# A change to a kernel

A Trainium2 kernel in raw Bass. Each change is traced through the code before it is run; then its result is given, and at the end why.

## The inputs

From the reference program:

~~~python
D_MODEL = 1024
BATCH = 1
SEQ = 2048
DEPTH = 1
DEC_BATCH = 8
DEC_SEQ = 4
PAST_LEN = 2048
PAGE_SIZE = 128
W_GROUP = D_MODEL // 4
D_MIX = 4 * W_GROUP
N_HEADS = 4
HEAD_DIM = W_GROUP // N_HEADS
N_IN_COLS = 9 * W_GROUP
CONV_A = 4
CONV_B = 3
RGLRU_C = 8.0
POOL_WINDOWS = (2, 4, 8, 16)
POOL_BUF = max(POOL_WINDOWS) - 1
POOL_GROUP = W_GROUP // len(POOL_WINDOWS)
D_FF = 4 * D_MODEL
Q_BLOCK = 128
SB_BIAS_INIT = -7.0
ALPHA = (2.0 * DEPTH) ** 0.25
BETA = (8.0 * DEPTH) ** -0.25
LN_EPS = 1e-5
kernel_name = "hybrid_parallel_heads_decode_step"
~~~

The reference program's inputs, by name, type and shape:

~~~text
x_prompt: float32 [1, 2048, 1024]
x_sample: float32 [8, 4, 1024]
cache_k: float32 [1, 160, 128, 4, 64]
cache_v: float32 [1, 160, 128, 4, 64]
state_rglru_h: float32 [1, 8, 256]
state_conv_a: float32 [1, 8, 3, 256]
state_conv_b: float32 [1, 8, 2, 256]
state_pool: float32 [1, 8, 15, 256]
page_table: int32 [8, 16]
ln_in_g: float32 [1024]
ln_in_b: float32 [1024]
w_in: float32 [1, 1024, 2304]
conv_a_w: float32 [1, 4, 256]
conv_a_b: float32 [1, 256]
lru_wa: float32 [1, 4, 64, 64]
lru_ba: float32 [1, 256]
lru_wx: float32 [1, 4, 64, 64]
lru_bx: float32 [1, 256]
lru_lambda: float32 [1, 256]
conv_b_w: float32 [1, 3, 256]
sb_bias: float32 [1, 4]
pool_w: float32 [1, 4, 64, 64]
pool_scale: float32 [1, 256]
w_out: float32 [1, 1024, 1024]
ln1_g: float32 [1, 1024]
ln1_b: float32 [1, 1024]
w_ff1: float32 [1, 1024, 4096]
w_ff2: float32 [1, 4096, 1024]
ln2_g: float32 [1, 1024]
ln2_b: float32 [1, 1024]
~~~

## The kernel

This version passes the check below. Parts that the changes do not touch are left out, as marked.

~~~python
from contextlib import ExitStack, contextmanager
import numpy as np
import concourse.bass as bass
from concourse import mybir
F32 = mybir.dt.float32
F32R = mybir.dt.float32r
I32 = mybir.dt.int32
ACT = mybir.ActivationFunctionType
ALU = mybir.AluOpType
P = 128
D = 1024
KT = D // P
# ... lines 13 to 16 left out
BLK = 416
NB = TOK // BLK
ROW = 104
NR = BLK // ROW
NC_IN = 18
FT = 32
HF = FT // 2
NN = 8
D1 = 4
PRO = KT + NN
SA_, SB_ = 0, HF - NN
SC_ = SB_ + HF
SD_ = SC_ + HF
SE_ = SD_ + D1
SD2 = SE_ + KT
SN_ = SD2 + HF - D1
STEPS = SN_ + NN
LAST = STEPS - KT - NN
TOTAL = PRO + (NB - 1) * STEPS + LAST
HD = 64
NH = 4
PAGE = 128
NPG = 16
PAST = NPG * PAGE
RING = 4
QT = SEQ // P
AHEAD = 2
# ... lines 44 to 49 stand in the diff
WINDOWS = (2, 4, 8, 16)
XA, GA, XB, GB, GC, Q, K, V, XP = range(9)
ORDER = [(g, c) for g in (XA, GA, XB, GC, GB, XP, K, V, Q) for c in (0, 1)]
AT = {gc: n for n, gc in enumerate(ORDER)}
K0 = AT[K, 0]
PCW, PCB, PBA, PBX, PLAM, PBW, PSC, PINV, NPV = 0, 4, 5, 6, 7, 8, 11, 12, 13
SO_H, SO_A, SO_B, SO_P = 0, 1 + DECB, 1 + DECB + BUFA * (1 + DECB), 1 + DECB + (BUFA + BUFB) * (1 + DECB)
SO_N = (1 + DECB) * (1 + BUFA + BUFB + BUFP)
NATB = NR * NB
XFB = NB * KT // 2
CONST_ALL = 16 * 18
def ext_of(tile, halo):
    a = SEQ + halo
    return tile[:, a:a + DECB * (halo + DECT)].rearrange("p (b t) -> p b t", b=DECB)
def new_of(tile):
    return tile[:, SEQ:TOK].rearrange("p (b t) -> p b t", b=DECB)
def ext_at(tile, halo):
    a = LASTW + halo
    return tile[:, a:a + DECB * (halo + DECT)].rearrange("p (b t) -> p b t", b=DECB)
def tile_of(t, k):
    return t[:, bass.ds(k, 1), :].rearrange("p o t -> p (o t)")
def rev(ap):
    return ap[:, ::-1]
def base_of(b):
# ... lines 74 to 104 left out
CH = SEQ // CHW
# ... lines 106 to 144 left out
def p_slot(p):
    return p if p < GRP else SLOT_OF.get(p, p % 2)
def last_p_step(p):
    return P_AT[p, NB - 1] if (p, NB - 1) in P_AT else P_AT[p, NB - 2]
def freed_by(p):
    return FREED.get(p, p - 2)
def p_taus(j, half):
    tau = 2 * (j - 78) + 1 + half
    return [tau] if 0 <= tau < ALONE else []
V_AT_STEP = {78: 0, 81: 1, 83: 2}
V_AT_SLOT = {24: 3, 40: 4, 60: 5, 80: 6, 110: 7}
def v_made(h, a):
    return 2 * a + h // 2
def v_tiles_done(tau):
    return len(V_AT_STEP) + len([t for t in V_AT_SLOT if t < tau])
TOPS = [t for t in range(N_UNITS) if SETS[t // 4][0] == SETS[t // 4][2]]
def last_bank(half, m):
    if half == 0:
        return (N_P + N_STEPS - 3 + m) % 3
    return last_bank(0, m - 1) if m else 3
def unit(t):
    v, i = divmod(t, 4)
    c, h, a = SETS[v]
    return v, i, CHW if a < c else (i + 1) * P, a == c
def build(nc, x_all, w_all, pvec, lnp, rows2, gates_a, gates_x, poolw, sbh, sbr, masks, ident_d, ck, cv, ptab,
          st_h, st_a, st_b, st_p, y_out, kv_out, so_out):
    ctx = ExitStack()
# ... lines 172 to 177 stand in the diff
        x1_d = nc.dram_tensor("x1_scratch", (KT, P, TOK), F32, kind="Internal").ap()
        vt_d = nc.dram_tensor("v_scratch", (CH, 2, P, 2, 4 * P), F32, kind="Internal").ap()
        y_d = nc.dram_tensor("mixed_scratch", (KT, P, TOK), F32, kind="Internal").ap()
# ... lines 181 to 188 stand in the diff
        hs = sb("hs", [P, 2, DECB])
        bias_h = sb("bias_h", [P, NH + 1])
        nbias_h = sb("nbias_h", [P, NH + 1])
        bn = sb("bn", [P, 4, 2, 6])
        mv = sb("mv", [P, 4, 2])
        var = sb("var", [P, 4])
        std = sb("std", [P, 4])
        rstd = sb("rstd", [P, 4])
        nmr = sb("nmr", [P, 4])
        gsel = sb("gsel", [P, 2, 3, P])
        lam = sb("lam", [P, 2, 8])
# ... lines 200 to 213 stand in the diff
                ax = sb("a_x", [P, 2, LASTW + BUFA + DECB * (BUFA + DECT)], F32, f)
                ag = sb("a_gate", [P, 2, BLK], F32, f)
                axc = sb("a_conv", [P, 2, BLK], F32, f)
                ar = sb("a_r", [P, BLK], F32, f)
                ai = sb("a_i", [P, BLK], F32, f)
                aq = sb("a_root", [P, BLK], F32, f)
                at = sb("a_t", [P, BLK], F32, f)
                ah_ = sb("a_state", [P, 2, BLK], F32, f)
                bx = sb("b_x", [P, BUFB + BLK], F32, f)
                bc = sb("b_c", [P, BUFB + BLK], F32, f)
                bg = sb("b_gate", [P, BLK], F32, f)
                bu = sb("b_u", [P, LASTW + BUFB + DECB * (BUFB + DECT)], F32, f)
                bo = sb("b_out", [P, BLK], F32, f)
                dx = sb("d_x", [P, 2, LASTW + BUFP + DECB * (BUFP + DECT)], F32, f)
                d1 = sb("d_sum_a", [P, LASTW + BUFP + DECB * (BUFP + DECT)], F32, f)
                d2 = sb("d_sum_b", [P, LASTW + BUFP + DECB * (BUFP + DECT)], F32, f)
# ... lines 230 to 236 stand in the diff
        def x_hi(b):
            return xearly[:, b, 0, :, :] if b < 2 else xlate[:, b - 2, 0, :, :]
        def x_lo(b):
            return xearly[:, b, 1, :, :] if b < 2 else xlate[:, b - 2, 1, :, :]
        def x_full(b, k, n=1):
            t = xf2 if b < NB - 1 and k >= 4 else xf
            return t[:, k % 4:k % 4 + n, :] if n > 1 else t[:, k % 4, :]
        def x_rows(b):
            return rows_b if b % 2 else rows_a
# ... lines 246 to 258 stand in the diff
            hh = sb("h_hi", [P, KT, BLK], F32R, e)
            hl = sb("h_lo", [P, KT, BLK], F32R, e)
            hf = sb("h_full", [P, 2, BLK], F32, e)
            ptb = sb("ptb", [1, DECB * NPG], I32, e)
            sb("behind_ptb", [P, 2 * BLK - P], F32, e)
            with ExitStack() as e4:
                khl = sb("k_hi_lo", [P, 2, 2, CHW], F32R, e4)
                vmk = sb("v_made", [P, 2, 4, P], F32R, e4)
                vhl = sb("v_hi_lo", [P, 4, P], F32R, e4)
# ... lines 268 to 274 stand in the diff
                sS = sb("s_sample", [P, PAST + SMP], F32, e4)
                kqs = sb("qkv_sample", [P, 6, SMP], F32, e4)
                knw = sb("k_new_hi_lo", [P, 2, 2, SMP], F32R, e4)
                vnw = sb("v_new_hi_lo", [SMP, 2, 2 * P], F32R, e4)
                wnw = sb("w_new_hi_lo", [SMP, DECB, 32], F32R, e4)
                sel = sb("row_pairs", [P, 2, 4, 8], F32, e4)
# ... lines 281 to 295 stand in the diff
            ytm = sb("y_low_part", [HD, CHW], F32, e)
            ych = sb("y_head", [HD, CHW], F32, e)
            with ExitStack() as e3:
                nat3 = sb("nat3", [P, NR, D], F32, e3)
            with ExitStack() as e3:
                pg = sb("pages", [P, RING, 4 * 2 * P], F32, e3)
# ... lines 302 to 310 stand in the diff
        s_xin, s_t1st = [sem("xin_in_a"), sem("xin_in_b")], [sem(f"x1_stored{n}") for n in range(4)]
        s_ve, s_std, s_nmr = sem("var_made"), sem("std_made"), sem("nmr_made")
        s_nat, s_natv = sem("tile_normalised"), sem("tile_normalised_by_vector")
        s_root = sem("root_tried")
        s_xr0 = [sem(f"first_rows_in{n}") for n in range(NR)]
        s_bt = sem("back_transposed")
        s_xh, s_xl = sem("x_hi_made"), sem("x_lo_made")
        s_pst, s_ev1 = sem("proj_step_done"), sem("proj_evacuated")
        s_stg = [sem(f"stage_stored{n}") for n in range(STG)]
        s_act, s_dve = sem("act_own"), sem("dve_own")
        s_ain = [sem("a_inputs_in0"), sem("a_inputs_in1")]
        s_bin = sem("b_inputs_in")
        s_din = [sem("d_inputs_in0"), sem("d_inputs_in1")]
        s_hin = sem("lru_states_in")
        s_mzero = sem("gate_weights_zeroed")
        s_axc, s_agp, s_agev, s_aact, s_amade = sem("a_conv_made"), sem("a_gates_done"), sem("a_gates_evacuated"), sem("a_act_done"), sem("ya_made")
        s_bmade = sem("yb_made")
        s_dmean, s_dgp, s_dev = sem("d_mean_made"), sem("d_product_done"), sem("yd_made")
        s_mst = [sem("ya_stored"), sem("yb_stored"), sem("yd_stored")]
        s_lam = sem("lambda_step")
        s_sodone = sem("states_collected")
        s_bm = sem("bmask_made")
        s_pt = sem("page_table_in")
        s_kqs = sem("sample_qkv_in")
# ... lines 335 to 344 left out
        s_kin2, s_khi, s_klo = sem("k_in"), sem("k_hi_made"), sem("k_lo_made")
# ... lines 346 to 378 left out
        def page_loads(eng, u):
# ... lines 380 to 382 left out
            ids = [eng.value_load(ptb[0:1, b * NPG + c * 4 + g:b * NPG + c * 4 + g + 1], min_val=0, max_val=cv.shape[0] - 1)
# ... lines 384 to 386 left out
            for g, page in enumerate(ids):
                eng.dma_start(pg[:, u % RING, g * 2 * P:(g + 1) * 2 * P], src[bass.ds(page, 1)].rearrange("o p n -> p (o n)")).then_inc(
# ... lines 389 to 408 left out
        block = ctx.enter_context(nc.Block())
        @block.sync
        def _(sp):
# ... lines 412 to 415 left out
            def load_raw(p):
                if p >= 2:
                    sp.wait_ge(s_wl, p - 1)
                sp.dma_start(raw[:, p % 2, :], w_all[AT[PORD[p]] if p < NC_IN else p]).then_inc(s_raw[p % 2], 16)
# ... lines 420 to 475 left out
            def load_weights(n):
                sp.wait_ge(s_wl, n + (NC_IN - 1))
                sp.dma_start(raw[:, n % 2, :], w_all[tile_at(n)]).then_inc(s_raw[n % 2], 16)
            def stored(g, half, c):
                if c < 2:
                    for d in range(c * CHW // BLK, (c * CHW + CHW - 1) // BLK + 1):
                        j = P_AT[P_OF[g, half], d]
                        sp.wait_ge(s_stg[j % STG], 16 * (j // STG + 1))
            def load_q(w):
                c, h = divmod(w, NH)
                stored(Q, h // 2, c)
                rows = proj_d[AT[Q, h // 2], HD * (h % 2):HD * (h % 2) + HD, c * CHW:(c + 1) * CHW]
# ... lines 488 to 491 left out
            def load_k(v):
                c, h, a = SETS[v]
                stored(K, h // 2, a)
                rows = kv_out[h // 2, HD * (h % 2):HD * (h % 2) + HD, a * CHW:(a + 1) * CHW]
# ... lines 496 to 499 left out
            def load_v_rows(m):
# ... lines 501 to 507 left out
                sp.dma_start(rows, kv_out[2 + pair, :, a * CHW:(a + 1) * CHW]).then_inc(s_vin2, 16)
# ... lines 509 to 518 left out
            def attention(tau):
# ... lines 520 to 529 left out
                if tau % 4 == 3 and (tau - 7) // 4 in FINAL:
# ... lines 531 to 533 left out
                    sp.dma_start(y_d[4 + h // 2, HD * (h % 2):HD * (h % 2) + HD, c * CHW:(c + 1) * CHW], ych[:, :]).then_inc(s_yc_st, 16)
# ... lines 535 to 642 left out
        def _(pe):
            def turn_back(b, k):
                if k == 0:
                    pe.wait_ge(s_nat, NR * (b + 1))
                    pe.wait_ge(s_natv, 2 * (b + 1))
                if k >= 4 or b:
                    pe.wait_ge(s_xfd if k % 2 else s_xfa, b * 4 + (k - 4) // 2 + 1)
                for j in range(NR):
                    ins = pe.transpose(PS[:, 4 + k % 4, j * ROW:(j + 1) * ROW], x_rows(b)[0:ROW, j, k * P:(k + 1) * P],
                                       ident[0:ROW, 0:ROW])
                ins.then_inc(s_bt, 1)
            def project(j, amid=(), turned=()):
                p, b = P_STEPS[j]
                pe.wait_ge(s_wl, p + 1)
                if j >= 3:
                    pe.wait_ge(s_ev1, j - 2)
                out = PS[:, j % 3, 0:BLK]
                for k in range(KT):
                    if p == 0:
                        pe.wait_ge(s_xl, b * KT + k + 1)
                    if k == KT // 2:
                        if j in V_AT_STEP:
                            turn_v(V_AT_STEP[j])
                        for tau in amid:
# ... lines 667 to 673 stand in the diff
                ins.then_inc(s_pst, 1)
            pe.wait_ge(s_const, 32)
            for k in range(KT):
                turn_back(0, k)
            for b in range(NB):
                for p in range(GRP):
                    if 0 < b < NB - 1 and p >= 2:
                        for k in range(4 * p - 8, 4 * p - 4):
                            turn_back(b + 1, k)
                    if b == 0 and p == 3:
                        for k in range(4):
                            turn_back(1, k)
                    project(b * GRP + p, turned=range(4, KT) if b == 0 and p == 3 else ())
            def a_gates(n):
                pe.wait_ge(s_axc, n + 1)
                for what in (0, 1):
                    if n:
                        pe.wait_ge(s_agev, 2 * n - 1 + what)
                    pe.matmul(PS[:, 6 + what, 0:BLK], gsel[:, n // NB, what, :], axc[:, n % 2, :], start=True, stop=True).then_inc(s_agp, 1)
            def d_product(n):
                pe.wait_ge(s_dmean, n + 1)
                if n:
                    pe.wait_ge(s_dev, n)
# ... lines 697 to 724 left out
            def weigh(v):
# ... lines 726 to 730 left out
                for j in range(4):
                    first = j * P if a == c else 0
                    pe.matmul(PS[:, 3, first:CHW], vhl[:, j, :], wth[:, j, first:CHW], start=(a == c and j == 0), stop=False)
                    ins = pe.matmul(PS[:, 3, first:CHW], vhl[:, j, :], wtl[:, j, first:CHW], start=False, stop=(a == 0 and j == 3))
# ... lines 735 to 748 left out
            def q_window(b, hp):
                return qw[:, (2 * b + hp) * P:(2 * b + hp + 1) * P]
# ... lines 751 to 776 left out
            def sample_scores(u):
# ... lines 778 to 781 left out
                for hp in range(2):
                    for part in range(2):
                        ins = pe.matmul(PS[:, 3, :], q_window(b, hp), ghl[:, u % 2, part, hp * CHW:(hp + 1) * CHW],
# ... lines 785 to 849 left out
            def dense(n, groups=range(KT)):
                kind, b, q, i = step_at(n)
                if 0 in groups:
                    pe.wait_ge(s_wl, n + (NC_IN + 1))
                    if n >= 3:
                        free_bank(n - 3)
                    else:
                        pe.wait_ge(s_ev1, N_P - 2 + n)
                order = KORD if kind == "out" or (kind == "up" and q == 3 and i == KT - 1) else range(KT)
                mh_, ml_ = (hh, hl) if kind == "down" else (ah, al)
                if kind == "late":
                    mh_, ml_ = x_hi(NB - 1), x_lo(NB - 1)
                out = PS[:, (N_P + n) % 3, 0:BLK]
                for g in groups:
                    k = order[g]
                    if b == 3 and n >= base_of(3) and g == 4:
                        sample(n - base_of(3), 1)
                    if n == KT and g == 2:
                        pe.wait_ge(s_oev, KT)
                        second_half(xr, 0)
                    if n == KT + 1 and g == 4:
                        norm1_back(0, range(4))
                    if i == 0:
                        if kind == "down":
                            pe.wait_ge(s_hl, b * FT + q * KT + k + 1)
                        elif kind == "up" and q == 0:
# ... lines 876 to 882 stand in the diff
                    if kind == "up" and q == 3 and i == KT - 1 and b < NB - 1 and g in (1, 3, 5):
                        ins.then_inc(s_afree, 1)
                if KT - 1 in groups:
                    ins.then_inc(s_step, 1)
            def last_tiles(half):
                for m in range(3):
                    n = N_STEPS - 3 + m
                    if half == 0:
                        pe.wait_ge(s_wl, n + (NC_IN + 1))
                        free_bank(n - 3)
                    cols = slice(2 * ROW * half, 2 * ROW * half + 2 * ROW)
                    if half and m:
                        pe.wait_ge(s_hev, m)
                    out = PS[:, last_bank(half, m), cols]
                    for k in range(KT):
# ... lines 898 to 904 stand in the diff
                    ins.then_inc(s_hstep, 1)
            def forward(src, e, j, lnb):
                for k in range(KT):
                    bank = 4 + 2 * (j % 2) + k // 4
                    ins = pe.transpose(PS[0:ROW, bank, (k % 4) * P:(k % 4 + 1) * P], src[:, k, j * ROW:(j + 1) * ROW], ident[:, :])
                ins.then_inc(s_ft, 1)
            def first_half(src):
                for j in range(NR):
                    for k in range(4):
                        ins = pe.transpose(PS[0:ROW, 4 + j, k * P:(k + 1) * P], src[:, k, j * ROW:(j + 1) * ROW], ident[:, :])
                    ins.then_inc(s_fh, 1)
            def second_half(src, done, js=range(NR)):
                for j in js:
                    pe.wait_ge(s_fc, done + j + 1)
                    for k in range(4):
                        ins = pe.transpose(PS[0:ROW, 4 + j, k * P:(k + 1) * P], src[:, 4 + k, j * ROW:(j + 1) * ROW], ident[:, :])
                    ins.then_inc(s_ft, 1)
            def norm1_row(b, j):
                if j == 0:
                    pe.wait_ge(s_oev, (b + 1) * KT)
                    if b == NB - 1:
                        pe.wait_ge(s_yse, 4)
                if j >= 2:
# ... lines 928 to 982 left out
                        norm2_row(b - 1, ROWS2.index(r))
                    if b >= 1 and r == 8:
                        pe.wait_ge(s_row, b * NR)
                    if b == 3:
                        sample(r, 0)
                if n in SLOT_AT:
                    attention(SLOT_AT[n])
                if n == 0:
                    for groups in (range(6), range(6, KT)):
                        for m in range(3):
                            dense(m, groups)
                elif 2 < n < N_STEPS - 3:
                    dense(n)
            last_tiles(0)
            last_tiles(1)
            pe.wait_ge(s_hev, 6)
            second_half(acc, NR, (2, 3))
        @block.scalar
        def _(act):
            own = Tally(act, s_act)
            def split_hi(p):
                act.wait_ge(s_raw[p % 2], 16 * (p // 2 + 1))
                if p >= 4:
# ... lines 1006 to 1012 stand in the diff
                act.wait_ge(s_ve, b + 1)
                act.activation(std[0:ROW, :], var[0:ROW, :], ACT.Sqrt).then_inc(s_std, 1)
            def block_norm(b):
                act.wait_ge(s_nmr, b + 1)
                for j in (0, 2):
                    row = x_rows(b)[0:ROW, j, :]
                    act.activation(row, row, ACT.Identity, bias=nmr[0:ROW, j:j + 1], scale=rstd[0:ROW, j:j + 1]).then_inc(s_nat, 2)
            def block_back(b, ks):
                for k in ks:
                    if k % 2 == 0:
                        act.wait_ge(s_bt, b * KT + k + 1)
                        place_free(act, s_xl, b, k)
                        act.activation(x_full(b, k), PS[:, 4 + k % 4, 0:BLK], ACT.Identity, bias=ln_gb[:, 1, k:k + 1],
                                       scale=ln_gb[:, 0, k:k + 1]).then_inc(s_xfa, 1)
                        wait_apart(act, s_xfa, b * 4 + k // 2 + 1)
                    else:
                        act.wait_ge(s_xfd, b * 4 + k // 2 + 1)
                    act.activation(x_hi(b)[:, k, :], x_full(b, k), ACT.Copy).then_inc(s_xh, 1)
            def put_out(j):
                act.wait_ge(s_pst, j + 1)
                if j >= STG:
                    act.wait_ge(s_stg[j % STG], 16 * (j // STG))
                act.activation(stage[:, j % STG, :], PS[:, j % 3, 0:BLK], ACT.Copy).then_inc(s_ev1, 1)
# ... lines 1036 to 1077 left out
            def d_act(n):
# ... lines 1079 to 1081 left out
                act.activation(d6[:, :], PS[:, 5, 0:BLK], ACT.Copy, bias=0.0, scale=pv[:, n // NB, PSC:PSC + 1]).then_inc(s_dev, 1)
            def round_q(w):
# ... lines 1084 to 1086 left out
                act.activation(qs[:, w % 2, :], qst[:, :], ACT.Copy).then_inc(s_qhi, 1)
            def round_k(v):
# ... lines 1089 to 1091 left out
                act.activation(khl[:, v % 2, 0, :], kst[:, :], ACT.Copy).then_inc(s_khi, 1)
            def round_v(m):
                act.wait_ge(s_vtr, m + 1)
                act.activation(vmk[:, :, :, 0:HD], PS[:, 4, :].rearrange("p (j h d) -> p h j d", h=2, d=HD), ACT.Copy).then_inc(s_vhi, 1)
# ... lines 1096 to 1108 left out
            def round_w(t):
# ... lines 1110 to 1113 left out
                nj = w // P
                act.activation(wth[:, 0:nj, i * P:(i + 1) * P], PS[:, 5 + 2 * (t % 2), 0:w].rearrange("p (j q) -> p j q", q=P),
                               ACT.Copy).then_inc(s_wth, 1)
            def low_part(w):
                act.wait_ge(s_av, FINAL[w] + 1)
                if w:
                    act.wait_ge(s_yc, w)
                act.activation(ytm[:, :], PS[HD:P, 3, :], ACT.Copy).then_inc(s_ylow, 1)
            def attention(tau):
                if 2 <= tau < N_UNITS + 2:
                    round_w(tau - 2)
                if tau < N_UNITS:
                    sigmoids(tau)
                if tau % 4 == 1 and (tau + 3) // 4 in FIRST:
                    round_q(FIRST.index((tau + 3) // 4))
                if tau % 4 == 2 and (tau + 2) // 4 < N_SETS:
                    round_k((tau + 2) // 4)
                if tau in V_AT_SLOT:
                    round_v(V_AT_SLOT[tau])
                if tau % 4 == 2 and (tau - 6) // 4 in FINAL:
                    low_part(FINAL.index((tau - 6) // 4))
            def hi_ahead(n):
                if n >= N_STEPS:
                    return
# ... lines 1138 to 1144 stand in the diff
                act.wait_ge(s_step, n + 1)
                if f >= 2:
                    act.wait_ge(s_hl, f - 1)
                if f == 0:
                    act.wait_ge(s_late, 32)
                act.activation(hf[:, f % 2, :], PS[:, (N_P + n) % 3, 0:BLK], ACT.Relu).then_inc(s_r, 1)
                wait_apart(act, s_r, f + 1)
                act.activation(hf[:, f % 2, :], hf[:, f % 2, :], ACT.Square).then_inc(s_hf, 1)
                wait_apart(act, s_hf, f + 1)
                act.activation(hh[:, i, :], hf[:, f % 2, :], ACT.Copy).then_inc(s_hh, 1)
            def late_out(i):
                act.wait_ge(s_step, KT + i + 1)
                act.activation(stage[:, i, :], PS[:, (N_P + KT + i) % 3, 0:BLK], ACT.Copy).then_inc(s_lev, 1)
            def split_y(b, g):
                k = KORD[2 * g]
                act.wait_ge(s_yin2 if k == 4 else s_yin, 16 * (b + 1) if k == 4 else 32 * (b + 1))
                if b:
                    if g < 3:
                        act.wait_ge(s_afree, (b - 1) * 3 + g + 1)
                    else:
                        act.wait_ge(s_step, base_of(b - 1) + 56)
                act.activation(ah[:, k:k + 2, :], yin[:, k:k + 2, :], ACT.Copy).then_inc(s_yh, 1)
            def row_std(e):
# ... lines 1168 to 1177 left out
            def half_copies(done):
                for j in range(NR):
                    act.wait_ge(s_fh, done + j + 1)
                    act.activation(nat3[0:ROW, j, 0:512], PS[0:ROW, 4 + j, :], ACT.Copy).then_inc(s_fc, 1)
# ... lines 1182 to 1193 left out
            def norm1_back(b, ks):
                for k in ks:
# ... lines 1196 to 1202 left out
                    act.activation(ah[:, k, :], xr[:, k, :], ACT.Copy).then_inc(s_xh, 1)
            def norm2_std(b, j):
                row_std(NR * min(2 * b + 2, 2 * NB - 1) + j)
            def z_low(e):
# ... lines 1207 to 1213 left out
                w = SMP if e < 2 else CHW
                at_ = half * SMP if e < 2 else 0
                act.activation(zlow[HD * half:HD * half + HD, 0:w], PS[HD - HD * half:P - HD * half, 3, at_:at_ + w], ACT.Copy).then_inc(s_zlow, 1)
            def sample_sigmoids(c):
                act.wait_ge(s_zadd, 2 if c < 0 else 4 + 2 * c)
                cols = slice(PAST, PAST + SMP) if c < 0 else slice(c * CHW, (c + 1) * CHW)
                w = SMP if c < 0 else CHW
                act.activation(sS[:, cols], zS[:, 0:w], ACT.Sigmoid, bias=bias_h[:, NH:NH + 1], scale=HD ** -0.5)
                act.activation(nS[:, cols], zS[:, 0:w], ACT.Sigmoid, bias=nbias_h[:, NH:NH + 1], scale=-HD ** -0.5).then_inc(s_sns, 1)
            def pages_hi(u):
# ... lines 1224 to 1231 left out
                act.activation(ghl[:, u % 2, 0, :], src, ACT.Copy).then_inc(s_ghi, 1)
            def sample_w_hi(k):
                act.wait_ge(s_wsT, k + 1)
                if k == 0:
                    act.activation(wnw[:, :, 0:16], PS[0:SMP, 5, 0:P].rearrange("p (b r) -> p b r", r=16), ACT.Copy)
                t = 4 * (3 - k)
                act.activation(wsp[:, t:t + 4, :, 0:16], PS[:, 4 + 2 * (k % 2), :].rearrange("p (j b r) -> p j b r", b=DECB, r=16),
                               ACT.Copy).then_inc(s_wsh, 1)
            def sample_rows(b):
                act.wait_ge(s_vac, b + 1)
                act.activation(yrow[32 * (b % 4):32 * (b % 4) + 32, b // 4, :], PS[0:32, 3 + 3 * (b % 2), 0:2 * P], ACT.Copy).then_inc(s_yrow, 1)
            def sample(r):
                if r == K_AT - 1:
                    act.wait_ge(s_vnt, 1)
                    act.activation(vnw[:, 0, :], PS[0:SMP, 4, 0:2 * P], ACT.Copy).then_inc(s_vnh, 1)
# ... lines 1247 to 1313 left out
                if n == KT + 1:
                    norm1_back(0, range(4))
                if n == PRE:
                    norm1_back(0, range(4, KT))
                if n == N_STEPS - 3:
                    act.wait_ge(s_out, 16 * NR * (NB - 1))
                    half_copies(NR)
                if b >= 0 and n < N_STEPS:
                    if b < NB - 1 and r == 55:
                        for g in range(3):
                            split_y(b + 1, g)
                    if b < NB - 1 and r in (65, 67):
                        norm1_rows(b + 1, (r - 65, r - 64))
                    if b < NB - 1 and r in (69, 70, 71):
                        norm1_back(b + 1, (2 * r - 138, 2 * r - 137))
                    if b >= 1 and r == 0:
                        norm1_back(b, (6, 7))
                    if b >= 1 and r in ROWS2:
                        norm2_std(b - 1, ROWS2.index(r))
            for js in ((0, 1), (2, 3)):
                act.wait_ge(s_ve, NB + NR * (2 * NB - 1) + js[1] + 1)
                act.activation(std[0:ROW, js[0]:js[1] + 1], var[0:ROW, js[0]:js[1] + 1], ACT.Sqrt).then_inc(s_std, 2)
        @block.vector
        def _(dve):
# ... lines 1338 to 1344 stand in the diff
                for j in range(NR):
                    if b == 0:
                        dve.wait_ge(s_xr0[j], 16)
                    for h in range(2):
                        ins = dve.bn_stats(bn[0:ROW, j, h, :], x_rows(b)[0:ROW, j, h * 512:(h + 1) * 512])
                own.up(ins)
                own.sync()
                if b:
                    dve.wait_ge(s_nmr, b)
                for j in range(NR):
                    ins = dve.bn_aggr(mv[0:ROW, j, :], bn[0:ROW, j, :, :])
                own.up(ins)
                own.sync()
                if b:
                    dve.wait_ge(s_std, b)
                dve.tensor_scalar(var[0:ROW, :], mv[0:ROW, :, 1], EPS, None, ALU.add).then_inc(s_ve, 1)
            def block_nmr(b):
                dve.wait_ge(s_std, b + 1)
                if b:
                    dve.wait_ge(s_nat, NR * b)
                own.up(dve.reciprocal(rstd[0:ROW, :], std[0:ROW, :]))
                own.sync()
                dve.scalar_tensor_tensor(out=nmr[0:ROW, :], in0=mv[0:ROW, :, 0], scalar=-1.0, in1=rstd[0:ROW, :], op0=ALU.mult,
                                         op1=ALU.mult).then_inc(s_nmr, 1)
# ... lines 1369 to 1372 left out
            def block_back(b, ks):
                for k in ks:
                    if k % 2:
# ... lines 1376 to 1379 left out
                        for d in (k - 1, k):
                            dve.wait_ge(s_xh, b * KT + d + 1)
                            dve.tensor_tensor(x_lo(b)[:, d, :], x_full(b, d), x_hi(b)[:, d, :].bitcast(F32), ALU.subtract).then_inc(s_xl, 1)
# ... lines 1383 to 1432 left out
            def conv(dst, src, b, c, col, taps, halo, bias):
                n0 = parts(b)
                for j in range(taps):
                    pairs = [(dst[:, 0:n0], src[:, j:j + n0])]
                    if b == NB - 1:
                        pairs.append((dst[:, n0:BLK].rearrange("p (b t) -> p b t", b=DECB),
# ... lines 1439 to 1501 left out
            def d_mix(n):
# ... lines 1503 to 1528 left out
                for rows, t in ((low, d1), (high, d2)):
                    own.up(dve.scalar_tensor_tensor(out=d5[rows, 0:n0], in0=t[rows, BUFP:BUFP + n0], scalar=pv[rows, c, PINV:PINV + 1],
                                                    in1=x[rows, BUFP:BUFP + n0], op0=ALU.mult, op1=ALU.subtract))
                    if b == NB - 1:
                        own.up(dve.scalar_tensor_tensor(out=d5[rows, n0:BLK].rearrange("p (b t) -> p b t", b=DECB),
                                                        in0=ext_at(t, BUFP)[rows][:, :, BUFP:], scalar=pv[rows, c, PINV:PINV + 1],
                                                        in1=ext_at(x, BUFP)[rows][:, :, BUFP:], op0=ALU.mult, op1=ALU.subtract))
                own.sync()
                if b == 0:
# ... lines 1538 to 1541 left out
                    op(dve.tensor_tensor(d5[:, 0:16], d5[:, 0:16], x[:, BUFP:BUFP + 16], ALU.subtract))
                dve.sem_inc(s_dmean, 1)
            def round_q(w):
                dve.wait_ge(s_qhi, w + 1)
                dve.tensor_tensor(qs[HD:P, w % 2, :], qst[HD:P, :], qs[HD:P, w % 2, :].bitcast(F32), ALU.subtract).then_inc(s_qlo, 1)
            def round_k(v):
                dve.wait_ge(s_khi, v + 1)
                dve.tensor_tensor(khl[:, v % 2, 1, :], kst[:, :], khl[:, v % 2, 0, :].bitcast(F32), ALU.subtract).then_inc(s_klo, 1)
            def round_v(m):
                dve.wait_ge(s_vhi, m + 1)
                dve.tensor_tensor(vmk[:, :, :, HD:P], PS[:, 4, :].rearrange("p (j h d) -> p h j d", h=2, d=HD),
                                  vmk[:, :, :, 0:HD].bitcast(F32), ALU.subtract).then_inc(s_vlo, 1)
# ... lines 1554 to 1566 left out
            def round_w(t):
                v, i, w, top = unit(t)
                dve.wait_ge(s_wth, t + 1)
                nj = w // P
                dve.tensor_tensor(wtl[:, 0:nj, i * P:(i + 1) * P], PS[:, 5 + 2 * (t % 2), 0:w].rearrange("p (j q) -> p j q", q=P),
                                  wth[:, 0:nj, i * P:(i + 1) * P].bitcast(F32), ALU.subtract).then_inc(s_wtl, 1)
            def head(w):
                dve.wait_ge(s_ylow, w + 1)
                if w:
                    dve.wait_ge(s_yc_st, 16 * w)
                dve.tensor_tensor(ych[:, :], ytm[:, :], PS[0:HD, 3, :], ALU.add).then_inc(s_yc, 1)
            def attention(tau):
                if 1 <= tau < N_UNITS + 1:
                    mult(tau - 1)
                if 2 <= tau < N_UNITS + 2:
                    round_w(tau - 2)
                if tau % 4 == 1 and (tau + 3) // 4 in FIRST:
                    round_q(FIRST.index((tau + 3) // 4))
                if tau % 4 == 2 and (tau + 2) // 4 < N_SETS:
                    round_k((tau + 2) // 4)
                if tau in V_AT_SLOT:
                    round_v(V_AT_SLOT[tau])
                if tau % 4 == 3 and (tau - 7) // 4 in FINAL:
                    head(FINAL.index((tau - 7) // 4))
            def lo_ahead(n):
# ... lines 1592 to 1598 stand in the diff
                ps = PS[:, (N_P + n) % 3, 0:BLK]
                if kind == "out":
                    if o == 0:
                        dve.wait_ge(s_x1in, 16 * (b + 1))
                    dve.scalar_tensor_tensor(out=xr[:, o, :], in0=xr[:, o, :], scalar=ALPHA, in1=ps, op0=ALU.mult,
                                             op1=ALU.add).then_inc(s_oev, 1)
                elif q == 0:
                    if o == 0 and b:
                        dve.wait_ge(s_ft, NR * (2 * b + 1))
                    dve.scalar_tensor_tensor(out=acc[:, o, :], in0=xr[:, o, :], scalar=ALPHA, in1=ps, op0=ALU.mult,
                                             op1=ALU.add).then_inc(s_fev, 1)
                else:
                    dve.tensor_tensor(acc[:, o, :], acc[:, o, :], ps, ALU.add).then_inc(s_fev, 1)
            def hidden_lo(n):
                kind, b, q, i = step_at(n)
                f = b * FT + q * KT + i
                dve.wait_ge(s_hh, f + 1)
                dve.tensor_tensor(hl[:, i, :], hf[:, f % 2, :], hh[:, i, :].bitcast(F32), ALU.subtract).then_inc(s_hl, 1)
            def split_y(b, g):
                k = KORD[2 * g]
                dve.wait_ge(s_yh, b * 4 + g + 1)
                dve.tensor_tensor(al[:, k:k + 2, :], yin[:, k:k + 2, :], ah[:, k:k + 2, :].bitcast(F32), ALU.subtract).then_inc(s_yl, 1)
            def row_var(e):
                j = e % NR
# ... lines 1623 to 1663 left out
            def last_rows(js, between):
# ... lines 1665 to 1674 left out
                for j in js:
                    for half in range(2):
                        row = nat3[0:ROW, j, half * 512:half * 512 + 512]
                        src = PS[0:ROW, 4 + j, :] if half else row
                        own.up(dve.scalar_tensor_tensor(out=row, in0=src, scalar=mv[0:ROW, j, 0:1],
                                                        in1=gb2[0:ROW, 0, half * 512:half * 512 + 512], op0=ALU.subtract, op1=ALU.mult))
# ... lines 1681 to 1701 left out
            def norm1_back(b, ks):
# ... lines 1703 to 1707 left out
                for k in ks:
                    dve.wait_ge(s_xh, (NB + b) * KT + k + 1)
                    dve.tensor_tensor(al[:, k, :], xr[:, k, :], ah[:, k, :].bitcast(F32), ALU.subtract).then_inc(s_xl, 1)
            def norm2_row(b, j):
# ... lines 1712 to 1718 left out
                op(dve.scalar_tensor_tensor(out=row, in0=PS[0:ROW, bank:bank + 2, :].rearrange("p a b -> p (a b)"),
                                            scalar=mv[0:ROW, j, 0:1], in1=gb2[0:ROW, 0, :], op0=ALU.subtract, op1=ALU.mult))
                dve.scalar_tensor_tensor(out=row, in0=row, scalar=rstd[0:ROW, j:j + 1], in1=gb2[0:ROW, 1, :], op0=ALU.mult,
                                         op1=ALU.add).then_inc(s_row, 1)
            def sample_new(part):
                if part == 0:
                    dve.wait_ge(s_kqs, 96)
                    op(dve.memset(qw[:, :].bitcast(F32), 0.0))
                def window(half, h, part):
                    rows = slice(HD * (h % 2), HD * (h % 2) + HD)
                    a = (2 * 4 * half + h // 2) * P + h * DECT + HD * (half ^ part)
                    return qw[rows, a:a + 4 * 272].rearrange("p (b s) -> p b s", s=272)[:, :, 0:DECT]
# ... lines 1731 to 1738 left out
                if part == 2:
                    for half in range(2):
                        for h in range(NH):
                            dve.tensor_tensor(window(half, h, 1), q_rows(half, h), window(half, h, 0).bitcast(F32), ALU.subtract).then_inc(s_qw, 1)
                    op(dve.tensor_copy(knw[:, 0, :, :], kqs[:, 2:4, :]))
                    dve.tensor_tensor(knw[:, 1, :, :], kqs[:, 2:4, :], knw[:, 0, :, :].bitcast(F32), ALU.subtract).then_inc(s_kn, 1)
                    ones = ident[:, :].rearrange("p (b h q s) -> p h q b s", b=4, h=2, q=2)
                    own.up(dve.tensor_tensor(sel[:, :, :, :], ones[:, 0], ones[:, 1], ALU.add))
            def v_new_lo():
                dve.wait_ge(s_vnh, 1)
                dve.tensor_tensor(vnw[:, 1, :], PS[0:SMP, 4, 0:2 * P], vnw[:, 0, :].bitcast(F32), ALU.subtract).then_inc(s_vnl, 1)
            def z_add(e):
                half = e % 2
                rows = slice(HD * half, HD * half + HD)
                w = SMP if e < 2 else CHW
# ... lines 1754 to 1758 left out
            def pages_lo(u):
                dve.wait_ge(s_ghi, u + 1)
                src = PS[:, 4 + 2 * (u % 2):6 + 2 * (u % 2), :].rearrange("p a b -> p (a b)") if u < 32 else pg[:, u % RING, :]
                dve.tensor_tensor(ghl[:, u % 2, 1, :], src, ghl[:, u % 2, 0, :].bitcast(F32), ALU.subtract).then_inc(s_glo, 1)
            def sample_scan(k):
                dve.wait_ge(s_sns, 5)
                first, last = (3 - k) * CHW, (4 - k) * CHW if k else PAST + SMP
# ... lines 1766 to 1776 left out
            def sample_w_lo(k):
                dve.wait_ge(s_wsh, k + 1)
                if k == 0:
                    own.up(dve.tensor_tensor(wnw[:, :, 16:32], PS[0:SMP, 5, 0:P].rearrange("p (b r) -> p b r", r=16),
                                             wnw[:, :, 0:16].bitcast(F32), ALU.subtract))
                t = 4 * (3 - k)
                dve.tensor_tensor(wsp[:, t:t + 4, :, 16:32], PS[:, 4 + 2 * (k % 2), :].rearrange("p (j b r) -> p j b r", b=DECB, r=16),
                                  wsp[:, t:t + 4, :, 0:16].bitcast(F32), ALU.subtract).then_inc(s_wsl, 1)
# ... lines 1785 to 1987 left out
def _channels(a):
    a = np.moveaxis(a, -1, 0)
    return np.ascontiguousarray(a.reshape((2, P) + a.shape[1:]))
def kernel(**inputs):
# ... lines 1992 to 2004 left out
    lnp = np.stack([f[k].reshape(KT, P) for k in ("ln_in_g", "ln_in_b", "ln1_g", "ln1_b")]).transpose(2, 0, 1)
    rows2 = np.broadcast_to(np.stack([f["ln2_g"][0], f["ln2_b"][0]]), (P, 2, D))
# ... lines 2007 to 2011 left out
    n_pool = f["cache_k"].shape[1]
# ... lines 2013 to 2027 left out
    args = [nc.dram_tensor(k, a.shape, mybir.dt.from_np(a.dtype), kind="ExternalInput").ap() for k, a in arrays.items()]
# ... lines 2029 to 2047 left out
~~~

## The check

Each version is built for the chip and then run in the instruction-level simulator with its race detector on. The run must end, and the outputs must be finite and agree with the reference within bounds. A version can fail by a data race, a semaphore race, a deadlock, NaN or inf, wrong values, a read of memory that it has not written, or a refusal by the build. The simulator fills memory that was never written with NaN and refuses most reads of bytes that still belong to an earlier tile.

## Change 1, to the kernel above

~~~diff
--- before.py
+++ after.py
@@ -44,6 +44,12 @@
 ZB = 3
 CHW = 512
 ALPHA = 2.0 ** 0.25
+LINES = 256
+HALF = KT // 2 * P
+ODD = 2 * HALF + BLK * 4 % LINES // 4
+WT = ODD + 2 * HALF
+X_AT = 0
+W_AT = (0, 64, 192)
 EPS = 1e-5
 RC = 8.0
 BUFA, BUFB, BUFP = 3, 2, 15
@@ -172,6 +178,11 @@
     with ctx:
         def sb(name, shape, dt=F32, stack=ctx):
             return stack.enter_context(nc.sbuf_tensor(name, shape, dt))
+        def sb_at(name, shape, dt, mod, stack=ctx):
+            short = (mod - (nc.sbuf_base + 31) // 32 * 32) % LINES
+            if short:
+                sb(f"before_{name}", [P, short // 4], F32, stack)
+            return sb(name, shape, dt, stack)
         def sem(name):
             return ctx.enter_context(nc.semaphore(name))
         proj_d = nc.dram_tensor("proj_scratch", (NC_IN, P, TOK), F32, kind="Internal").ap()
@@ -181,8 +192,7 @@
         PS = ctx.enter_context(nc.psum_tensor("PS", [P, 8, 512], F32))
         ident = sb("ident", [P, P])
         raw = sb("w_raw", [P, 2, KT * P])
-        wh = sb("w_hi", [P, 2, KT * P], F32R)
-        wl = sb("w_lo", [P, 2, KT * P], F32R)
+        whl = [sb_at(f"w_hi_lo_{n}", [P, WT], F32R, W_AT[n]) for n in range(2)]
         pv = sb("pv", [P, 2, NPV])
         ln_gb = sb("ln_gb", [P, 4, KT])
         mask = sb("mask", [P, DECT + 32])
@@ -200,14 +210,11 @@
         so = sb("so", [P, 2, SO_N])
         bmask = sb("bmask", [P, DECB, DECT])
         with ExitStack() as e1:
-            xlate = sb("x_late", [P, NB - 2, 2, KT, BLK], F32R, e1)
+            xlate = sb_at("x_late", [P, NB - 2, 2, KT, BLK], F32R, X_AT, e1)
             stage = sb("stage", [P, STG, BLK], F32, e1)
             xearly = sb("x_early", [P, 2, 2, KT, BLK], F32R, e1)
             with ExitStack() as f:
-                whp = [sb("w_hi_2", [P, KT * P], F32R, f)]
-                wlp = [sb("w_lo_2", [P, KT * P], F32R, f)]
-                whp.append(sb("w_hi_3", [P, KT * P], F32R, f))
-                wlp.append(sb("w_lo_3", [P, KT * P], F32R, f))
+                whl += [sb_at("w_hi_lo_2", [P, WT], F32R, W_AT[2], f), sb_at("w_hi_lo_3", [P, WT], F32R, W_AT[0], f)]
                 rows_a = sb("rows_a", [P, NR, D], F32, f)
                 xf = sb("x_full", [P, 4, BLK], F32, f)
             with ExitStack() as f:
@@ -230,7 +237,7 @@
                 d5 = sb("d_mean", [P, BLK], F32, f)
                 d6 = sb("d_out", [P, BLK], F32, f)
         with ExitStack() as e1:
-            sb("x2_and_x3", [P, 2, 2, KT, BLK], F32, e1)
+            sb_at("x2_and_x3", [P, 2, 2, KT, BLK], F32, X_AT, e1)
             rows_b = sb("rows_b", [P, NR, D], F32, e1)
             sb("behind_rows_b", [P, P], F32, e1)
             xf2 = sb("x_full_2", [P, 4, BLK], F32, e1)
@@ -246,13 +253,13 @@
         def wp_hi(p):
             if p >= NC_IN:
                 return w_hi(p - NC_IN)
-            return wh[:, p_slot(p), :] if p_slot(p) < 2 else whp[p_slot(p) - 2][:, :]
+            return whl[p_slot(p)], 0
         def wp_lo(p):
             if p >= NC_IN:
                 return w_lo(p - NC_IN)
-            return wl[:, p_slot(p), :] if p_slot(p) < 2 else wlp[p_slot(p) - 2][:, :]
+            return whl[p_slot(p)], 1
         with ExitStack() as e:
-            ah = sb("a_hi", [P, KT, BLK], F32R, e)
+            ah = sb_at("a_hi", [P, KT, BLK], F32R, X_AT, e)
             al = sb("a_lo", [P, KT, BLK], F32R, e)
             xr = sb("x_residual", [P, KT, BLK], F32, e)
             acc = sb("mlp_sum", [P, KT, BLK], F32, e)
@@ -268,7 +275,7 @@
                 qs = sb("q_hi_lo", [P, 2, CHW], F32R, e4)
                 nP = sb("n_prompt", [P, 5, CHW + 1], F32, e4)
                 sP = sb("s_prompt", [P, 3, CHW], F32, e4)
-                wth = sb("wT_hi", [P, 4, CHW], F32R, e4)
+                wth = sb_at("wT_hi", [P, 4, CHW], F32R, X_AT, e4)
                 wtl = sb("wT_lo", [P, 4, CHW], F32R, e4)
             with ExitStack() as e4:
                 ghl = sb("pages_hi_lo", [P, 2, 2, 4 * 2 * P], F32R, e4)
@@ -281,15 +288,14 @@
                 ycs = sb("ycs", [P, 2, SMP], F32, e4)
                 with ExitStack() as e5:
                     nS = sb("n_sample", [P, PAST + SMP + 1], F32, e5)
-                    qw = sb("q_windows", [P, 2368], F32R, e5)
+                    qw = sb_at("q_windows", [P, 2368], F32R, X_AT, e5)
                     zS = sb("z_sample", [P, CHW], F32, e5)
                     zlow = sb("z_low_part", [P, CHW], F32, e5)
                 with ExitStack() as e5:
                     wsp = sb("wT_sample", [P, NPG, DECB, 32], F32R, e5)
                     yrow = sb("y_rows", [P, 2, 2 * P], F32, e5)
             sb("x0_and_x1", [P, 2, 2, KT, BLK], F32, e)
-            whc = sb("w_hi_c", [P, KT * P], F32R, e)
-            wlc = sb("w_lo_c", [P, KT * P], F32R, e)
+            wc = sb_at("w_hi_lo_c", [P, WT], F32R, W_AT[2], e)
             gb2 = sb("gb2", [P, 2, D], F32, e)
             kst = sb("k_rows", [P, CHW], F32, e)
             qst = sb("q_rows", [P, CHW], F32, e)
@@ -302,9 +308,16 @@
             with ExitStack() as e3:
                 yin = sb("y_block", [P, KT, BLK], F32, e3)
         def w_hi(n):
-            return wh[:, n % 3 - 1, :] if n % 3 else whc[:, :]
+            return whl[n % 3 - 1] if n % 3 else wc, 0
         def w_lo(n):
-            return wl[:, n % 3 - 1, :] if n % 3 else wlc[:, :]
+            return whl[n % 3 - 1] if n % 3 else wc, 1
+        def halves(w):
+            return bass.AP(w[0], w[1] * HALF, [[WT, P], [ODD, 2], [P, KT // 2], [1, P]])
+        def raw_halves(n):
+            return raw[:, n % 2, :].rearrange("p (k h c) -> p h k c", h=2, c=P)
+        def w_at(w, k):
+            a = w[1] * HALF + k % 2 * ODD + k // 2 * P
+            return w[0][:, a:a + P]
         s_const = sem("const_in")
         s_raw = [sem("raw_in0"), sem("raw_in1")]
         s_wh, s_wl = sem("w_hi_made"), sem("w_lo_made")
@@ -667,7 +680,7 @@
                             attention(tau)
                         for d in turned:
                             turn_back(1, d)
-                    w_h, w_l = wp_hi(p)[:, k * P:(k + 1) * P], wp_lo(p)[:, k * P:(k + 1) * P]
+                    w_h, w_l = w_at(wp_hi(p), k), w_at(wp_lo(p), k)
                     pe.matmul(out, w_h, x_hi(b)[:, k, :], start=(k == 0), stop=False)
                     pe.matmul(out, w_h, x_lo(b)[:, k, :], start=False, stop=False)
                     ins = pe.matmul(out, w_l, x_hi(b)[:, k, :], start=False, stop=(k == KT - 1))
@@ -876,7 +889,7 @@
                             pe.wait_ge(s_xl, (NB + b) * KT + k + 1)
                         elif kind == "out" and g % 2 == 0:
                             pe.wait_ge(s_yl, b * 4 + g // 2 + 1)
-                    w_h, w_l = w_hi(n)[:, k * P:(k + 1) * P], w_lo(n)[:, k * P:(k + 1) * P]
+                    w_h, w_l = w_at(w_hi(n), k), w_at(w_lo(n), k)
                     pe.matmul(out, w_h, mh_[:, k, :], start=(g == 0), stop=False)
                     pe.matmul(out, w_h, ml_[:, k, :], start=False, stop=False)
                     ins = pe.matmul(out, w_l, mh_[:, k, :], start=False, stop=(g == KT - 1))
@@ -898,7 +911,7 @@
                         if half and m == 0 and k == KT // 2:
                             pe.wait_ge(s_hev, 3)
                             second_half(acc, NR, (0, 1))
-                        w_h, w_l = w_hi(n)[:, k * P:(k + 1) * P], w_lo(n)[:, k * P:(k + 1) * P]
+                        w_h, w_l = w_at(w_hi(n), k), w_at(w_lo(n), k)
                         pe.matmul(out, w_h, hh[:, k, cols], start=(k == 0), stop=False)
                         pe.matmul(out, w_h, hl[:, k, cols], start=False, stop=False)
                         ins = pe.matmul(out, w_l, hh[:, k, cols], start=False, stop=(k == KT - 1))
@@ -1006,7 +1019,7 @@
                     act.wait_ge(s_pst, last_p_step(freed_by(p)) + 1)
                 if p == FIN + 1:
                     act.wait_ge(s_mst[0], 16 * 2 * NB)
-                act.activation(wp_hi(p), raw[:, p % 2, :], ACT.Copy).then_inc(s_wh, 1)
+                act.activation(halves(wp_hi(p)), raw_halves(p), ACT.Copy).then_inc(s_wh, 1)
             def norm(src, dst, j, col):
                 act.activation(dst, src, ACT.Identity, bias=nmr[0:ROW, col:col + 1], scale=rstd[0:ROW, col:col + 1]).then_inc(s_nat, 1)
             def block_std(b):
@@ -1138,7 +1151,7 @@
                 if n >= 3:
                     act.wait_ge(s_step, n - 2)
                 act.wait_ge(s_raw[n % 2], 16 * (NC_IN // 2 + 1 + n // 2))
-                act.activation(w_hi(n), raw[:, n % 2, :], ACT.Copy).then_inc(s_wh, 1)
+                act.activation(halves(w_hi(n)), raw_halves(n), ACT.Copy).then_inc(s_wh, 1)
             def hidden(n):
                 kind, b, q, i = step_at(n)
                 f = b * FT + q * KT + i
@@ -1338,7 +1351,7 @@
             own = Tally(dve, s_dve)
             def split_lo(p):
                 dve.wait_ge(s_wh, p + 1)
-                dve.tensor_tensor(wp_lo(p), raw[:, p % 2, :], wp_hi(p).bitcast(F32), ALU.subtract).then_inc(s_wl, 1)
+                dve.tensor_tensor(halves(wp_lo(p)), raw_halves(p), halves(wp_hi(p)).bitcast(F32), ALU.subtract).then_inc(s_wl, 1)
             def block_var(b):
                 if b:
                     dve.wait_ge(s_xin[b % 2], 16 * NR * (b // 2 + b % 2))
@@ -1592,7 +1605,7 @@
                 if n >= N_STEPS:
                     return
                 dve.wait_ge(s_wh, n + (NC_IN + 1))
-                dve.tensor_tensor(w_lo(n), raw[:, n % 2, :], w_hi(n).bitcast(F32), ALU.subtract).then_inc(s_wl, 1)
+                dve.tensor_tensor(halves(w_lo(n)), raw_halves(n), halves(w_hi(n)).bitcast(F32), ALU.subtract).then_inc(s_wl, 1)
             def result(n):
                 kind, b, q, o = step_at(n)
                 dve.wait_ge(s_step, n + 1)
~~~

### Trace

1. Hunks in order.
- Constants LINES, HALF, ODD, WT, X_AT, W_AT: layout numbers.
- `sb_at`: a pad tensor, then a tensor at a chosen address mod 256.
- `wh`/`wl` become `whl[0..1]`, each [P, WT].
- `xlate` aligned; `whp`/`wlp` become `whl[2..3]`.
- `x2_and_x3` aligned.
- `wp_hi`/`wp_lo` return a (tensor, part) pair; `ah` aligned.
- `wth` aligned. `qw` aligned; `whc`/`wlc` become `wc`.
- `w_hi`/`w_lo` return pairs; `halves`, `raw_halves`, `w_at` are new.
- Three PE loops read through `w_at`.
- Two ACT and two DVE splits write through `halves`. No semaphore or PSUM bank changes.

2. Layout numbers. KT=8 gives HALF = 512. BLK*4 = 1664, 1664 % 256 = 128, so ODD = 1024+32 = 1056 and WT = 2080 (8320 bytes). `halves` with part 0 covers 0..511 and 1056..1567; part 1 covers 512..1023 and 1568..2079. The last element is 512+1056+3*128+127 = 2079, inside the row. The parts are disjoint; the gap 1024..1055 is never named.

3. Does `w_at` find what `halves` stored? `"p (k h c) -> p h k c"` with h=2, c=128 puts raw chunk 2k+h at h*1056 + k*128. `w_at` for chunk 0 gives 0, for chunk 5 gives 1056+256, for chunk 7 gives 1056+384, plus 512 for the low part. These agree, and each slice is 128 contiguous columns.

4. Are the operands legal? The first dim `[WT, P]` steps exactly one row, which the Trainium skill's SBUF page demands of dim 0; later dims stay inside 2080. Three free dims on a DVE tensor_tensor match the three 3-D patterns named for that instruction on the scalar-operand page, and `round_v` already uses that rank. All operands are fp32-sized, so the bitcast keeps the shape.

5. Python forms. `return whl[n % 3 - 1] if n % 3 else wc, 0` parses as a pair whose first item is the conditional. For n=0,1,2 it yields wc, whl[0], whl[1], as before. `whl +=` stands in `build` itself, not in an inner function, so the list is extended before any closure runs.

6. Ordering of a slot. ACT writes hi and increments `s_wh`; DVE's `split_lo` waits `s_wh` p+1, writes lo and increments `s_wl`; `project` waits `s_wl` p+1, `dense` waits n+19. The interleaving of hi and lo in one tensor adds no access outside that chain. Refill still waits on `s_pst` or `s_step` (n-2). `raw` is refilled after `s_wl`. This place is closed.

7. Space, in bytes from an aligned base. ident 512, raw 8192: 8704. whl_0: 17024. Pad 192, whl_1: 17216..25536. pv to mask: 25952. hs to nmr: 26432. gsel 3072, lam 64: 29568. so 1512 and bmask: 31232 = 122*256, so no pad. xlate 79872, stage (four lines, as hf, ptb and behind_ptb total 6656), xearly 53248: 171008. In the last stack: pad 192, wc 8320, gb2 8192, four 2048-byte tiles, then 16384 of nat3 or pages: 41280. The total is 212288 against 208 KiB = 212992, 704 spare. A few aligned constants at the base would add at most 256 through the first alignment. It fits, narrowly; the Trainium skill calls the limit approximate.

8. Do the overlays still coincide? xlate, `x2_and_x3` and `ah` start from the same base with the same pad. xlate is 312*256, stage 26*256, xearly 208*256, so `x0_and_x1` still lies on xearly, and `wc` lies exactly on whl_2 (relative 192..8512). hh and hl still lie on block 4 of xlate.

9. Do the padded inner tiles overrun? The prompt set: 8192+4096+2048+4096 = 18432, nP to 28704, sP to 34848, pad 224, wth at 35072, wtl ends 51456, below 53248. The sample set: ycs ends 29568, nS to 37892, qw at 38144..47616, zS, zlow ends 51712. Neither reaches wc. wsp (29568..45952) still overlays nS and qw, and yrow (to 48000) still overlays qw and zS, the same pairs as before.

10. Which overlays are new beyond `x0_and_x1`? Relative addresses: whl_3 is 8704..17024, rows_a 17024..33408, xf to 40064. Mixer tiles: ax 0, ag 3552, axc 6880, ar 10208, ai, aq, at 15200..16864, ah_ 16864..20192. Formerly slot 3 ended at 16384. So ah_'s first 160 bytes now meet slot 3. Can a late weight in slot 3 destroy them? Those are columns 0..39 of even n; the state columns of the last block lie at 383 and beyond. They feed the ya products, and `act.wait_ge(s_mst[0], 16 * 2 * NB)` at p == FIN + 1 holds refills until all ya is stored. First use of ah_ comes after ar, which already overlaid slot 3.

11. Last stack: gb2 8512..16704, kst 16704..18752, qst to 20800, ytm, ych to 24896. Formerly kst began at 16384, just past slot 3; now its first 320 bytes share slot 3's last low columns. Is slot 3 read while `load_k` fills kst, near step 78? That needs a late weight in slot 3. SLOT_OF, FREED and P_STEPS are left out, and the fallback is `p % 2`, so the printed lines do not show slot 3 live then. The suspicion stays open but unproven. The other tiles (qst over ah_ and bx, pages over bg onward, yin to 38208) meet the same neighbours as before.

12. A correction to step 10's scope: xf now reaches 40064 and meets more of d6, and d1 meets rows_a. Both belong to the input normalisation, whose buffers d2 and dx already shared; no new lifetime arises.

13. Weighing. Indexing, legality, ordering and space close. The riskiest new access is kst over the tail of whl_3; if slot 3 held a late weight, a data race would be the first failure. No printed line establishes that, and the other new accesses are closed by the waits or the address arithmetic. The forecast is a pass with real doubt about that overlap.

Verdict before the run: it passes the check (chance of passing: 64 in 100).

### Result

The version failed with a data race.

~~~text
RaceCondition: Single-core race (core 0)
WRITE(k_rows) without proper synchronization with prior op READ(w_hi_lo_3) which is PE instruction #2130, but this WRITE is only synchronized with PE instructions through #2097. The current op is SDMA packets on HWDGE queue of SP (qSPDynamicHW) engines 0,1,2,3,4,5,6,7,8,9,10,11,12,13,14,15 (#172 on engine 0).
Prior Instruction I-5896 :  PE Matmult out=[dt.float32@PS_set+512:[[4096, 128], [1, 416]]] in=[dt.float32r@x_late_set+2912:[[19968, 128], [1, 416]], dt.float32r@w_hi_lo_3_set+1952:[[2080, 128], [1, 128]]] start_tensor_calc=False stop_tensor_calc=True tile_size=(128, 128) tile_position=(0, 0)  update:S[proj_step_done]++1
Current Instruction I-388 :  SP DMACopy wait:S[k_lo_made]>=2 out=[dt.float32@k_rows_set:[[512, 64], [1, 512]]] in=[dt.float32@kv_out_set+266240:[[2080, 64], [1, 512]]] queue=qSPDynamicHW mode=Copy oob_is_err=True cce_op=AluOpType.bypass single_packet=False ant_dge_precooked=False  update:S[k_in]+=16
~~~

## Trying a fix

Step 11 found this: `k_rows` lies on the last 320 bytes of `w_hi_lo_3`. The READ at `w_hi_lo_3_set+1952` covers columns 1952 to 2079, and `k_rows` meets 2000 to 2079. `load_k` orders only PE #2097, not #2130. `kst` must start past that slot.

~~~diff
--- before.py
+++ after.py
@@ -298,4 +298,5 @@
             wc = sb_at("w_hi_lo_c", [P, WT], F32R, W_AT[2], e)
             gb2 = sb("gb2", [P, 2, D], F32, e)
+            sb("behind_gb2", [P, 80], F32, e)
             kst = sb("k_rows", [P, CHW], F32, e)
             qst = sb("q_rows", [P, CHW], F32, e)
~~~

The 320-byte spacer moves `kst` from 16704 to 17024, exactly the end of slot 3, so its loads again need no order with that weight. `qst`, `ytm` and `ych` meet the same mixer tiles as before the change. The total rises from 212288 to 212608, leaving 384 bytes of 212992, or about 128 if the base costs one more line. A hidden later fault is the main remaining risk. Chance of passing: 84 in 100.

The patched version passed the check.

The run confirms that moving `kst` by 320 bytes ends the race and that the larger total fits; the patched version was not run on a chip. It cures the fault, adds no wait and keeps the whole change. It gives up 320 bytes of space, and its literal 80 does not follow `WT` or `W_AT` if they change.

## Why change 1 failed

The deciding rule comes from the message: a write over bytes that an earlier instruction on another engine reads needs a path of waits from that read or a barrier between them. Before the change none was needed, because slot 3 ended and `kst` began at the same relative byte, 16384. The change moved the slot's end to 17024 and `kst` only to 16704.

Results on a chip could be wrong: nothing orders the pair, and the Trainium skill's architecture page calls unsynchronised access to the same memory a real hazard. K rows landing early would replace low weight parts.

The trace in hindsight. Step 11 went wrong. It found the exact bytes ("its first 320 bytes share slot 3's last low columns") but let go because "the printed lines do not show slot 3 live then".

Step 10 had already treated slot 3 as refilled late, quoting `act.wait_ge(s_mst[0], 16 * 2 * NB)`. That guard at `p == FIN + 1` points to a late weight written over the ya tiles, which lie under slots 2 and 3. `p_taus` also places attention slots inside projection steps, with tau 0 at j = 77 for `half` 1, so K loads run amid projections. The old layout put `kst` exactly at slot 3's end, a sign that the two lifetimes may meet. `SLOT_OF` itself is left out, so the exact step was not computable.

The message agrees: if the first group holds four weights, one per slot, block 2 in slot 3 would be projection step 11, bank 2. The read's matmul writes bank 1, hence it uses a later weight. Step 13 then ranked this real fault below a pass.

To carry over. When padding moves tiles that overlay each other by address, compare every pair whose bytes newly meet, first those that used to end and begin at the same byte. Treat a new overlap as a possible race until a path of waits, or another order that the hardware keeps, is shown between the two users.
